# A change to a kernel

A Trainium2 kernel in Tile. Each change is traced through the code before it is run; then its result is given, and at the end why.

## The inputs

From the reference program:

~~~python
D_MODEL = 2048
BATCH = 1
SEQ = 256
DEPTH = 2
N_A = DEPTH // 2
N_B = DEPTH - N_A
POOL_WINDOWS = (2, 4, 8, 16)
N_POOL_GROUPS = len(POOL_WINDOWS)
POOL_GROUP_DIM = D_MODEL // N_POOL_GROUPS
QK_NOPE_DIM = 128
QK_ROPE_DIM = 64
V_HEAD_DIM = 128
N_HEADS = D_MODEL // V_HEAD_DIM
KV_LORA_RANK = D_MODEL // 4
Q_LORA_RANK = ((1536 * D_MODEL // 7168 + 127) // 128) * 128
Q_HEAD_DIM = QK_NOPE_DIM + QK_ROPE_DIM
SM_SCALE = Q_HEAD_DIM ** -0.5
ROPE_THETA = 10000.0
Q_BLOCK = 128
FFN_DIM = ((8 * D_MODEL // 3 + 255) // 256) * 256
N_MOD = 6
EPS = 1e-6
kernel_name = "yoco_pool_mla_adaln_trunk"
_drawn_inputs = setup_inputs
def setup_inputs(seed: int = 0) -> dict:
    key = jax.random.key(seed)
    ks = jax.random.split(key, 32)
    f32 = jnp.float32
    def nrm(k, shape, std):
        return jax.random.normal(k, shape, f32) * std
    def gain(k, shape):
        return 1.0 + 0.02 * jax.random.normal(k, shape, f32)
    D, F, H = D_MODEL, FFN_DIM, N_HEADS
    positions = (jax.random.randint(ks[2], (BATCH, 1), 0, 1024, dtype=jnp.int32)
                 + jnp.arange(SEQ, dtype=jnp.int32)[None, :])
    return {
        "x": nrm(ks[0], (BATCH, SEQ, D), 1.0),
        "c": nrm(ks[1], (BATCH, D), 1.0),
        "positions": positions,
        "mod_w": nrm(ks[3], (DEPTH, D, N_MOD * D), 0.5 * D ** -0.5),
        "mod_b": nrm(ks[4], (DEPTH, N_MOD * D), 0.02),
        "norm_mix": gain(ks[5], (DEPTH, D)),
        "norm_ffn": gain(ks[6], (DEPTH, D)),
        "pool_w": nrm(ks[7], (N_A, N_POOL_GROUPS, POOL_GROUP_DIM, POOL_GROUP_DIM), POOL_GROUP_DIM ** -0.5),
        "pool_scale": gain(ks[8], (N_A, D)),
        "kv_mod_w": nrm(ks[9], (D, 2 * D), 0.5 * D ** -0.5),
        "kv_mod_b": nrm(ks[10], (2 * D,), 0.02),
        "kv_in_norm": gain(ks[11], (D,)),
        "w_dkv": nrm(ks[12], (D, KV_LORA_RANK), D ** -0.5),
        "kv_norm": gain(ks[13], (KV_LORA_RANK,)),
        "w_uk": nrm(ks[14], (KV_LORA_RANK, H * QK_NOPE_DIM), KV_LORA_RANK ** -0.5),
        "w_uv": nrm(ks[15], (KV_LORA_RANK, H * V_HEAD_DIM), KV_LORA_RANK ** -0.5),
        "w_kr": nrm(ks[16], (D, QK_ROPE_DIM), D ** -0.5),
        "w_dq": nrm(ks[17], (N_B, D, Q_LORA_RANK), D ** -0.5),
        "q_norm": gain(ks[18], (N_B, Q_LORA_RANK)),
        "w_uq": nrm(ks[19], (N_B, Q_LORA_RANK, H * Q_HEAD_DIM), Q_LORA_RANK ** -0.5),
        "w_o": nrm(ks[20], (N_B, H * V_HEAD_DIM, D), (H * V_HEAD_DIM) ** -0.5),
        "ffn_gate": nrm(ks[21], (DEPTH, D, F), D ** -0.5),
        "ffn_up": nrm(ks[22], (DEPTH, D, F), D ** -0.5),
        "ffn_down": nrm(ks[23], (DEPTH, F, D), F ** -0.5),
        "final_norm": gain(ks[24], (D,)),
    }
def setup_inputs(seed=0):
    import zlib
    import numpy as np
    out = dict(_drawn_inputs(seed))
    spreads = {}
    factors = {'norm_mix': 8.0,
     'norm_ffn': 6.677,
     'pool_scale': 8.0,
     'kv_mod_b': 8.0,
     'kv_in_norm': 26.648,
     'kv_norm': 33.003,
     'q_norm': 26.88,
     'final_norm': 8.107}
    for name, (base, spread) in spreads.items():
        noise = np.random.default_rng([zlib.crc32(name.encode()), seed]).standard_normal(out[name].shape)
        drawn = base * np.exp(spread * noise) if base else spread * noise
        out[name] = __import__('jax').numpy.asarray(drawn.astype(out[name].dtype))
    for name, factor in factors.items():
        out[name] = (out[name] * factor).astype(out[name].dtype)
    return out
~~~

## The kernel

This version passes the check below. Parts that the changes do not touch are left out, as marked.

~~~python
from contextlib import ExitStack, nullcontext
import numpy as np
import concourse.bass as bass
import concourse.tile as tile
from concourse import mybir
from concourse._compat import with_exitstack
F32 = mybir.dt.float32
F32R = mybir.dt.float32r
I32 = mybir.dt.int32
BF16 = mybir.dt.bfloat16
AF = mybir.ActivationFunctionType
ALU = mybir.AluOpType
AX = mybir.AxisListType
P = 128
T = 256
NT = T // P
D = 2048
KD = D // P
CH = 512
ND = D // CH
F = 5632
NF = F // CH
# ... lines 23 to 26 left out
HALF = ROPE // 2
QH = NOPE + ROPE
LORA = 512
KL = LORA // P
KO = H * NOPE // CH
SCALE = QH ** -0.5
EPS = 1e-6
WINDOWS = (2, 4, 8, 16)
NEG = -1e30
MAGIC = 12582912.0
STRIP = 32
NSTRIP = P // STRIP
C_ID = 0
C_MASK = C_ID + P
C_SWAP = C_MASK + P
C_FREQ = C_SWAP + P
# ... lines 43 to 50 stand in the diff
BEGUN = 6
ASIDE = 5
FFN0_UNITS, MLA_UNITS, HEAD_UNITS, WO_UNITS, FFN1_UNITS = 95, 6, 16, 8, 60
LATE, MLA_LATE, WO_LATE = 3, 9, 3
FOLD_WAIT, GATE_WAIT = 2, 1
V_NM, V_NF, V_KVIN, V_KVN, V_QN, V_PS, V_END = 0, 32, 64, 80, 84, 88, 104
def shape_constants():
    con = np.zeros((P, C_END), np.float32)
    con[:, C_ID:C_ID + P] = np.eye(P, dtype=np.float32)
    q = np.arange(P)
    con[:, C_MASK:C_MASK + P] = np.where(q[None, :] <= q[:, None], 0.0, NEG)
    con[q, C_SWAP + (q ^ HALF)] = 1.0
    freq = (10000.0 ** (-np.arange(0, ROPE, 2, dtype=np.float64) / ROPE)).astype(np.float32)
    con[:, C_FREQ] = freq[q % HALF]
    con[:, C_FOLD:C_FOLD + P] = q[:, None] % 32 == q[None, :] % 32
# ... lines 66 to 72 stand in the diff
        lag = t[None, :] - t[:, None]
        cnt = np.minimum(t + 1, w).astype(np.float32)
        full = np.where((lag >= 0) & (lag < w), np.float32(1.0) / cnt[None, :], np.float32(0.0))
        full = (full - np.eye(T, dtype=np.float32)).astype(np.float32)
        band[:, g, :T] = full[:P]
        band[:, g, T:] = full[P:, P:]
    return con, band.reshape(P, -1)
@with_exitstack
def tile_trunk(ctx: ExitStack, tc: tile.TileContext, a: dict, out: bass.AP):
    nc = tc.nc
    sync, act, dve, pe, pool = nc.sync, nc.scalar, nc.vector, nc.tensor, nc.gpsimd
    const = ctx.enter_context(tc.tile_pool(name="const", bufs=1))
    work = ctx.enter_context(tc.tile_pool(name="work", bufs=1))
    psum = ctx.enter_context(tc.tile_pool(name="psum", bufs=8, space=bass.MemoryType.PSUM))
    dram = ctx.enter_context(tc.tile_pool(name="dram", bufs=1, space=bass.MemoryType.DRAM))
    n_names = [0]
    def nm(s):
        n_names[0] += 1
        return f"{s}_{n_names[0]}"
    def raw_t(shape, dt=F32):
        return work.tile(shape, dt, tag="raw", bufs=6, name=nm("raw"))
    def hl_t(shape, dt=F32R):
        return work.tile(shape, dt, tag="hl", bufs=6, name=nm("hl"))
    def act_t(shape, dt=F32R):
        return work.tile(shape, dt, tag="act", bufs=8, name=nm("act"))
    def t2k(shape, dt=F32):
        return work.tile(shape, dt, tag="t2k", bufs=7, name=nm("t2k"))
    def small(shape, dt=F32, bufs=4):
        return work.tile(shape, dt, tag="sm", bufs=bufs, name=nm("sm"))
    def gate_t(shape, dt=F32):
        return work.tile(shape, dt, tag="gate", bufs=1, name=nm("gate"))
    def ps_t():
        return psum.tile([P, CH], F32, tag="ps", name=nm("ps"))
    x = const.tile([P, NT, D], F32, name="x")
    xn = [act_t([P, D], F32) for _ in range(NT)]
    con = const.tile([P, C_END], F32, name="con")
    ident = con[:, C_ID:C_ID + P]
    mask = con[:, C_MASK:C_MASK + P]
    swap = con[:, C_SWAP:C_SWAP + P]
    fold = con[:, C_FOLD:C_FOLD + P]
    crow = t2k([KD, P])
    vrows = t2k([V_END, P])
    brows = t2k([5 * KD, P])
    def load_x(tok):
        sync.dma_start(xn[tok], a["x"][0, tok * P:(tok + 1) * P, :])
    def load_rows(first, name, pattern, **sizes):
        src = a[name].rearrange(pattern, q=P)
        sync.dma_start(vrows[first:first + src.shape[0]], src)
# ... lines 121 to 128 stand in the diff
    load_ahead()
    load_rows(V_NM, "norm_mix", "l (r q) -> (l r) q")
    load_ahead()
    load_rows(V_NF, "norm_ffn", "l (r q) -> (l r) q")
    load_rows(V_KVIN, "kv_in_norm", "(r q) -> r q")
    load_x(1)
    load_rows(V_KVN, "kv_norm", "(r q) -> r q")
    load_ahead()
    load_rows(V_QN, "q_norm", "l (r q) -> (l r) q")
    load_rows(V_PS, "pool_scale", "l (r q) -> (l r) q")
    load_ahead()
    sync.dma_start(brows, a["mod_b"][0, :5 * D].rearrange("(r q) -> r q", q=P))
    band = hl_t([P, len(WINDOWS), BAND_W], F32)
    sync.dma_start(band, a["band"].rearrange("p (g n) -> p g n", g=len(WINDOWS)))
    load_ahead()
    ones_r = const.tile([P, P], F32R, name="ones")
    ones = t2k([P, P])
    pool.memset(ones, 1.0)
    act.activation(ones_r, ones, AF.Copy)
    ones = ones_r.bitcast(F32)
    mhalf = const.tile([P, NT], F32, name="mhalf")
    pool.memset(mhalf, -0.5)
    front = work.tile([P, KD * (STRIP + 7) + STRIP], F32, tag="acc", bufs=2, name="front")
    s_strip = front[:, :KD * STRIP].rearrange("p (k m) -> p k m", m=STRIP)
    one_strip = front[:, KD * (STRIP + 7):]
# ... lines 154 to 160 left out
    s_col = const.tile([P, KD], F32, name="s_col")
    act.activation(s_col, cps[:, :KD], AF.Silu)
    dve.tensor_copy(s_strip[:, :, 0], s_col)
    vcol = const.tile([P, V_PS], F32, name="vcol")
    def vectors():
# ... lines 166 to 171 left out
        for i in range(5):
            dve.tensor_scalar(out=bcol[:, i], in0=bps[:, i * KD:(i + 1) * KD], scalar1=1.0 if i in (1, 4) else 0.0,
                              scalar2=None, op0=ALU.add)
    cols = const.tile([P, 10, KD], F32, name="cols")
    class Part:
        def __init__(self, w, b, done):
            self.w, self.b, self.done, self.kt = w, b, done, 0
        def unit(self):
            if self.kt == 0:
                self.acc = work.tile([P, D], F32, tag="acc", bufs=2, name=nm("acc"))
                pool.memset(self.acc, 0.0)
                sync.dma_start(self.acc[0:1, :], self.b)
            r = raw_t([P, D])
            sync.dma_start(r, self.w[self.kt * P:(self.kt + 1) * P, :])
            self.add(r)
            self.kt += 1
            if self.kt == KD:
                self.done(self.acc)
        def add(self, r):
            dve.scalar_tensor_tensor(out=self.acc, in0=r, scalar=s_col[:, self.kt:self.kt + 1],
# ... lines 192 to 205 stand in the diff
        def use(self, r):
            last = self.kt + self.rows == KD
# ... lines 208 to 221 stand in the diff
        def sum(self, weights, r, last):
            first = self.bank is None
# ... lines 224 to 240 stand in the diff
        def unit(self):
            pick = slice(self.col, self.col + CH)
            if self.kt == 0:
                self.acc = work.tile([P, 2, CH], F32, tag="acc", bufs=2, name=nm("acc"))
                pool.memset(self.acc, 0.0)
                sync.dma_start(self.acc[0:1], self.b.rearrange("o (i n) -> o i n", i=2)[:, :, pick])
            r = raw_t([P, 2, 2, CH])
            rows = self.w[self.kt * P:(self.kt + 2) * P, :].rearrange("(k p) (i n) -> p k i n", p=P, i=2)
            for k in range(2):
                sync.dma_start(r[:, k], rows[:, k, :, pick])
            for k in range(2):
# ... lines 252 to 257 stand in the diff
    def folded(acc, n, fin):
        tr = raw_t([P, n])
        dve.transpose(tr, acc)
        part = acc[:, :n // 32]
        dve.tensor_reduce(out=part, in_=tr.rearrange("p (b j) -> p b j", j=32), axis=AX.X, op=ALU.add)
        def finish():
            pt = ps_t()
            pe.matmul(pt[:, :n // 32], lhsT=fold, rhs=part, start=True, stop=True)
            v = pt[:, :n // 32].rearrange("p (k r) -> p k r", r=4)
            for r in range(4):
                rows = slice(32 * r, 32 * r + 32)
                fin(v[rows, :, r], rows)
        pending.append((FOLD_WAIT, finish))
    def to_cols_folded(fin):
        return lambda acc: folded(acc, D, fin)
    def shift_to(i):
        return to_cols_folded(lambda pt, rows: dve.tensor_copy(cols[rows, i, :], pt))
    def scale_to(i, g):
        return to_cols_folded(lambda pt, rows: dve.scalar_tensor_tensor(
            out=cols[rows, i, :], in0=pt, scalar=1.0, in1=vcol[rows, g:g + KD], op0=ALU.add, op1=ALU.mult))
    gates = {}
    def gate_to(name):
        def done(acc):
            hi, lo = gate_t([P, D], F32R), work.tile([P, D], F32R, tag="acc", bufs=2, name=nm("acc"))
            act.activation(hi, acc, AF.Copy)
            dve.tensor_tensor(out=lo, in0=acc, in1=hi.bitcast(F32), op=ALU.subtract)
            def finish():
                banks = [ps_t() for _ in range(ND)]
                for j in range(ND):
                    js = slice(j * CH, (j + 1) * CH)
                    pe.matmul(banks[j], lhsT=ones_r, rhs=hi[:, js], start=True, stop=False)
                    pe.matmul(banks[j], lhsT=ones_r, rhs=lo[:, js], start=False, stop=True)
                gates[name] = gate_t([P, D])
                for j in range(ND):
                    act.activation(gates[name][:, j * CH:(j + 1) * CH], banks[j], AF.Copy)
            pending.append((GATE_WAIT, finish))
        return done
    def mod_part(l, i, done):
        cs = slice(i * D, (i + 1) * D)
        return Part(a["mod_w"][l][:, cs], a["mod_b"][l:l + 1, cs], done)
    def kv_part(i, done):
        cs = slice(i * D, (i + 1) * D)
        return Part(a["kv_mod_w"][:, cs], a["kv_mod_b"][None, cs], done)
    C_SM0, C_AM0, C_SF0, C_AF0, C_SKV, C_AKV, C_SM1, C_AM1, C_SF1, C_AF1 = range(10)
    background = []
    def push(part, units=KD):
        background.extend([part] * units)
    def pump(n):
        for _ in range(min(n, len(background))):
            background.pop(0).unit()
    rate, credit, goal = [0.0], [0.0], [10 ** 6]
    held = [False]
    def hold():
        held[0] = True
    def release(left, units):
        held[0] = False
# ... lines 314 to 325 left out
    def flush(*ins):
        todo = [f for wait, f in pending if wait == 0 or not ins]
        pending[:] = [(wait - 1, f) for wait, f in pending if wait and ins]
# ... lines 329 to 333 left out
    def split(r, shape):
        tick()
        hi, lo = hl_t(shape), hl_t(shape)
        with tc.high_priority(offset=100):
            hi_ins = act.activation(hi, r, AF.Copy)
        with tc.high_priority(offset=100):
            lo_ins = dve.tensor_tensor(out=lo, in0=r, in1=hi.bitcast(F32), op=ALU.subtract)
        flush(hi_ins, lo_ins)
        return hi, lo
    early, w_load = {}, [None]
    def w_unit(src):
        if repr(src) in early:
            return early.pop(repr(src))
        shape = [P, KL, src.shape[1]]
        r = raw_t(shape)
        w_load[0] = sync.dma_start(r, src.rearrange("(k p) n -> p k n", p=P))
# ... lines 350 to 360 stand in the diff
        for u in range(len(tiles)):
            hi, lo = w_unit(src[u * CH:(u + 1) * CH, :])
            proj_unit(banks, tiles[u], hi, lo, u == 0, u == len(tiles) - 1)
        return banks
    ssq = [None]
    def stat_start():
        ssq[0] = work.tile([P, NT, ND], F32, tag="ssq", bufs=2, name=nm("ssq"))
    def stat_piece(tok, j, src=None):
        junk = work.tile([P, CH], BF16, tag="junk", bufs=1, name=nm("junk"))
        src = x[:, tok, :] if src is None else src
        act.activation(junk, src[:, j * CH:(j + 1) * CH], AF.Square, accum_out=ssq[0][:, tok, j:j + 1])
    def rsqrt_mean(dst, ss, n):
        v = small([P, NT])
        dve.tensor_scalar(out=v, in0=ss, scalar1=1.0 / n, scalar2=EPS, op0=ALU.mult, op1=ALU.add)
        pool.tensor_tensor(out=dst, in0=v, in1=mhalf, op=ALU.pow)
    def stat_finish():
        with tc.high_priority(offset=2000):
            ss = small([P, NT])
            dve.tensor_reduce(out=ss, in_=ssq[0], axis=AX.X, op=ALU.add)
            rstd = work.tile([P, NT], F32, tag="rstd", bufs=2, name=nm("rstd"))
            rsqrt_mean(rstd, ss, D)
        return rstd
    def scaled(rstd, j, pressing=False):
        pieces = []
        for tok in range(NT):
            xr = t2k([P, CH])
            piece, scale = x[:, tok, j * CH:(j + 1) * CH], rstd[:, tok:tok + 1]
# ... lines 388 to 394 left out
    def turned_pieces(pieces):
        pts = []
        for h2 in range(2):
            pt = ps_t().rearrange("p (k t) -> p k t", k=2)
# ... lines 399 to 405 left out
    def modulated(pts, j, c_scale, c_shift):
        flush()
        t_ = act_t([P, 2, KL, T])
        with urgent() if j == 0 else nullcontext():
            for k in range(KL):
                scale, bias = (cols[:, i, j * KL + k:j * KL + k + 1] for i in (c_scale, c_shift))
                full = t2k([P, T])
# ... lines 413 to 427 left out
    aside = {}
    def stream_aside(l):
        if l == 0:
            return
        aside[l] = dram.tile([P, NT, D], F32, name=nm("aside"))
        with tc.issue_after(w_load[0].ins):
            sync.dma_start(aside[l], x)
    class StreamEnd:
        def __init__(self, l, gate):
            self.gate = gate
            self.parts = [act_t([P, D], F32) for _ in range(NT)]
            for tok in range(NT):
                sync.dma_start(self.parts[tok], aside[l][:, tok])
            self.fn = None
            if l == DEPTH - 1:
                self.fn = act_t([P, D], F32)
                sync.dma_start(self.fn, a["final_norm"][None, :].to_broadcast([P, D]))
            for j in range(ND):
                js = slice(j * CH, (j + 1) * CH)
                for tok in range(NT):
                    part, piece = self.parts[tok][:, js], x[:, tok, js]
                    dve.tensor_tensor(out=piece, in0=piece, in1=gate[:, js], op=ALU.mult)
                    dve.tensor_tensor(out=part, in0=piece, in1=part, op=ALU.add)
        def piece(self, bank, tok, j):
            js = slice(j * CH, (j + 1) * CH)
            part, piece = self.parts[tok][:, js], x[:, tok, js]
            with urgent():
# ... lines 455 to 457 left out
                if self.fn:
                    dve.tensor_tensor(out=part, in0=piece, in1=self.fn[:, js], op=ALU.mult)
        def finish(self, tok):
            rstd = stat_finish_of(tok)
            for half in range(2):
                part = self.parts[tok][:, half * D // 2:(half + 1) * D // 2]
                if half == 0:
                    act.activation(part, part, AF.Copy, scale=rstd)
                else:
                    dve.tensor_scalar(out=part, in0=part, scalar1=rstd, scalar2=None, op0=ALU.mult)
                sync.dma_start(out[0, tok * P:(tok + 1) * P, half * D // 2:(half + 1) * D // 2], part)
    def add_gated(bank, g, tok, j):
        js = slice(j * CH, (j + 1) * CH)
        t_ = t2k([P, CH])
        with urgent():
            dve.tensor_tensor(out=t_, in0=bank, in1=g[:, js], op=ALU.mult)
            dve.tensor_tensor(out=x[:, tok, js], in0=x[:, tok, js], in1=t_, op=ALU.add)
            stat_piece(tok, j)
    GATE, UP = range(2)
    def ffn_weights(l):
# ... lines 478 to 484 stand in the diff
            hi, lo = w_unit(self.w[j * CH:(j + 1) * CH, :])
# ... lines 486 to 494 stand in the diff
                if j == 0:
                    act.activation(part, banks[tok], AF.Copy)
                else:
                    dve.tensor_tensor(out=part, in0=banks[tok], in1=part, op=ALU.add)
        def result(self):
            return [self.banks[tok] if self.held else self.part[:, tok, :] for tok in range(NT)]
    def begin(l, chunks, held):
        begun = {}
        for c in chunks:
            begun[c] = [Begun(w, c, c in held) for w in ffn_weights(l)[:2]]
            if c not in held:
                shape = [P, 2, NT, CH]
                both = gate_t(shape) if c == 1 else act_t(shape, F32)
                for i in range(2):
                    begun[c][i].part = both[:, i]
        return begun
    def ffn(l, hT, gate_name, begun, then):
        wd = ffn_weights(l)[2]
# ... lines 513 to 518 left out
        def transposed(c):
            m = act_t([P, 2, KL, T])
            for tok in range(NT):
                pt = ps_t()
# ... lines 523 to 529 left out
        def down(i):
            g = GROUPS[i]
            last = g[-1] == NF - 1
# ... lines 533 to 536 left out
            for j in range(ND):
                js = slice(j * CH, (j + 1) * CH)
                banks = [ps_t() for _ in range(NT)]
                if last and j == ND - 1:
                    hold()
                if last and j == ND - 1 and l == DEPTH - 1:
                    weights = [w_unit(wd[c * CH:(c + 1) * CH, js]) for c in g]
# ... lines 544 to 549 left out
                for c in g:
                    hi, lo = w_unit(wd[c * CH:(c + 1) * CH, js])
# ... lines 552 to 578 left out
    def rope_tables():
# ... lines 580 to 585 left out
        parts, rest = [], two_pi
# ... lines 587 to 592 left out
        for unit in (65536.0, 1.0):
# ... lines 594 to 597 left out
        angc = t2k([P, T])
        dve.tensor_scalar(out=angc, in0=ang, scalar1=float(np.pi / 2), scalar2=None, op0=ALU.add)
        dve.tensor_scalar(out=kk, in0=angc, scalar1=float(np.pi), scalar2=-two_pi, op0=ALU.is_gt, op1=ALU.mult)
        dve.tensor_tensor(out=angc, in0=angc, in1=kk, op=ALU.add)
        for t_ in (ang, angc):
            dve.tensor_scalar(out=t_, in0=t_, scalar1=3.1415925, scalar2=-3.1415925, op0=ALU.min, op1=ALU.max)
        act.activation(cos_t, angc, AF.Sin)
        act.activation(sin_t, ang, AF.Sin)
        dve.tensor_scalar(out=sin_t, in0=sin_t, scalar1=con[:, C_SIGN:C_SIGN + 1], scalar2=None, op0=ALU.mult)
    def rope_start(bank):
        t_ = t2k([P, 2, T])
        act.activation(t_[:, 0, :], bank, AF.Copy)
        return t_
    def rope_end(t_, dsts):
        pt = ps_t()
        pe.matmul(pt[:, :T], lhsT=swap, rhs=t_[:, 0, :], start=True, stop=True)
        dve.tensor_tensor(out=t_[:, 1, :], in0=pt[:, :T], in1=sin_t, op=ALU.mult)
        dve.tensor_tensor(out=t_[:, 0, :], in0=t_[:, 0, :], in1=cos_t, op=ALU.mult)
        for rows, dst in dsts:
            dve.tensor_tensor(out=dst, in0=t_[rows, 0, :], in1=t_[rows, 1, :], op=ALU.add)
# ... lines 618 to 639 stand in the diff
                todo = KD // 2 if j + 1 >= ND - late else 0
                for n, (c, which) in enumerate((c, w) for c in begun for w in (GATE, UP)):
                    if n == 2 * len(begun) - 1:
                        hT.append(hidden(j + 1, pieces))
                    begun[c][which].block(j, hT[j])
                    if n == 2 * len(begun) - 5:
                        pieces = ahead(j + 1)
                    if todo:
                        pump(1)
# ... lines 649 to 663 stand in the diff
    block = Strips(3, True, block_cols)
    pooled, flat, wp, norm = {}, {}, {}, {}
    def pool_half(g, h2):
        if h2 == 0:
            norm[g] = []
            for tok in range(NT):
                n_ = t2k([P, CH])
                dve.tensor_scalar(out=n_, in0=xn[tok][:, g * CH:(g + 1) * CH], scalar1=rstd[:, tok:tok + 1], scalar2=None,
                                  op0=ALU.mult)
                norm[g].append(n_)
            pt = ps_t()
            pe.matmul(pt[:, :T], lhsT=ones, rhs=band[:, g, :T], start=True, stop=False)
            pe.matmul(pt[:, P:T], lhsT=ones, rhs=band[:, g, T:], start=False, stop=True)
            dve.tensor_copy(flat_all[:, g, :], pt[:, :T])
        pt = ps_t().rearrange("p (k t) -> p k t", k=2)
        for i in range(2):
            for tok in range(NT):
                ks = slice(g * CH + (2 * h2 + i) * P, g * CH + (2 * h2 + i + 1) * P)
                pe.transpose(pt[:, i, tok * P:(tok + 1) * P], xn[tok][:, ks], ident)
        act.activation(xT[:, g * KL + 2 * h2:g * KL + 2 * h2 + 2, :], pt, AF.Copy)
        pt = ps_t().rearrange("p (k t) -> p k t", k=2)
# ... lines 685 to 688 left out
        act.activation(pool_all[g // 2][:, g % 2, 2 * h2:2 * h2 + 2, :], pt, AF.Copy)
    def load_pool_w(g):
        wp[g] = act_t([P, KL, CH], F32)
        sync.dma_start(wp[g], a["pool_w"][0, g].rearrange("(k p) n -> p k n", p=P))
    def pool_modulate(g):
        for k in range(KL):
            kt = g * KL + k
            sh = t2k([P, T])
            act.activation(sh, flat_all[:, g, :], AF.Copy, scale=cols[:, C_SM0, kt:kt + 1])
            d_ = pool_all[g // 2][:, g % 2, k, :]
            dve.scalar_tensor_tensor(out=d_, in0=d_, scalar=cols[:, C_AM0, kt:kt + 1], in1=sh, op0=ALU.mult, op1=ALU.add)
    mixed = {}
    ysum = [t_.rearrange("p (g k t) -> p g k t", g=2, k=KL) for t_ in xn]
    def pool_product(g, n):
        if n % 2 == 0:
            mixed[g] = ps_t().rearrange("p (n t) -> p n t", n=2)
        ns = slice(n * P, (n + 1) * P)
        for k in range(KL):
            pe.matmul(mixed[g][:, n % 2, :], lhsT=wp[g][:, k, ns], rhs=pool_all[g // 2][:, g % 2, k, :],
# ... lines 708 to 735 stand in the diff
    def turn_back(g):
        for tok in range(NT):
            pt = ps_t()
            for k in range(KL):
                pe.transpose(pt[:, k * P:(k + 1) * P], xT[:, g * KL + k, tok * P:(tok + 1) * P], ident)
            dve.tensor_copy(back[tok][:, g * CH:(g + 1) * CH], pt)
# ... lines 742 to 758 stand in the diff
            act.activation(t_[:, 0, k, :], full, AF.Copy)
            mod_ins[0] = dve.tensor_tensor(out=t_[:, 1, k, :], in0=full, in1=t_[:, 0, k, :].bitcast(F32),
                                           op=ALU.subtract)
        return t_
# ... lines 763 to 770 stand in the diff
        then(6 + i, pool_half, i // 2, i % 2)
    then(16, rope_tables)
    for g in range(ND):
# ... lines 774 to 786 stand in the diff
        back = [t_.rearrange("p g k t -> p (g k t)") for t_ in pool_all]
        stat_start()
        for tok in range(NT):
            for j in range(ND):
                stat_piece(tok, j, xn[tok])
# ... lines 792 to 806 stand in the diff
    push(kv_part(0, shift_to(C_SKV)))
    push(kv_part(1, scale_to(C_AKV, V_KVIN)))
    push(mod_part(1, 0, shift_to(C_SM1)))
    push(mod_part(1, 1, scale_to(C_AM1, V_NM + KD)))
    push(mod_part(1, 2, gate_to("mla")))
    for j in range(ND):
        push(sf_block(1, j, C_SF1, C_AF1), KD // 2)
    push(mod_part(1, 5, gate_to("ffn1")))
    n_ffn1, n_blocks, n_mix = KD, KD // 2, KD
    n_late = n_ffn1 + LATE * n_blocks
    n_all = n_ffn1 + ND * n_blocks + n_mix
    hT, begun = start_ffn(0, first, hidden_T, lambda j, parts: halves_T(j, parts), ND - 1)
    plan(n_all + MLA_LATE, FFN0_UNITS)
    def then_attention():
        w_early(a["w_dkv"][0:CH, :])
    rstd = ffn(0, hT, "ffn0", begun, then_attention)
# ... lines 823 to 825 left out
    with tc.issue_after(mod_ins[0].ins):
        release(n_all, MLA_UNITS)
        ckv = [ps_t() for _ in range(NT)]
        for j in range(ND):
# ... lines 830 to 834 left out
            hi, lo = w_unit(a["w_dkv"][j * CH:(j + 1) * CH, :])
# ... lines 836 to 854 left out
        for tok in range(NT):
# ... lines 856 to 859 left out
        t_ = act_t([P, 2, KL, T])
        nat = []
        for tok in range(NT):
# ... lines 863 to 865 left out
        for h2, pt in enumerate(turned_pieces(nat)):
# ... lines 867 to 875 left out
    def keys_values(g):
# ... lines 877 to 880 left out
        hi, lo = w_unit(a["w_uk"][:, gs])
        head_T(kT, KG, lambda h, k: hi[:, k, h * P:(h + 1) * P], lambda h, k: lo[:, k, h * P:(h + 1) * P], ckvT)
        vb = proj(a["w_uv"][:, gs], [ckvT])
        for tok in range(NT):
            act.activation(v[:, tok, :], vb[tok], AF.Copy)
        return kT, v
    def head_T(dst, n, wh, wl, t_):
        for h0 in range(0, n, 2):
            pt = ps_t().rearrange("p (h t) -> p h t", h=2)
# ... lines 890 to 915 left out
        hi, lo = w_unit(a["w_dq"][0][j * CH:(j + 1) * CH, :])
# ... lines 917 to 951 left out
        t_ = rope_start(qb[:, :T])
# ... lines 953 to 1011 left out
        hi, lo = w_unit(w_o[u * CH:(u + 1) * CH, 0:CH])
        proj_unit(ob, oT[u], hi, lo, u == 0, u == KO - 1)
    late = None
# ... lines 1015 to 1029 left out
        late = probs
# ... lines 1031 to 1041 left out
        for tok in range(NT):
            add_gated(ob[tok], gates["mla"], tok, j)
    rstd = stat_finish()
    hT, begun = start_ffn(1, modulated(turned_pieces(scaled(rstd, 0, True)), 0, C_AF1, C_SF1),
                          lambda j: scaled(rstd, j),
                          lambda j, pieces: modulated(turned_pieces(pieces), j, C_AF1, C_SF1), LATE)
# ... lines 1048 to 1056 left out
    con, band = shape_constants()
# ... lines 1058 to 1067 left out
~~~

## The check

Each version is built for the chip and then run in the instruction-level simulator with its race detector on. The run must end, and the outputs must be finite and agree with the reference within bounds. A version can fail by a data race, a semaphore race, a deadlock, NaN or inf, wrong values, a read of memory that it has not written, or a refusal by the build. The simulator fills memory that was never written with NaN and refuses most reads of bytes that still belong to an earlier tile. Tile gives a tile its slot at its first write; tiles of one tag take their slots in the order in which the code first writes them, while other ready work may be reordered; a deadlock over slots is found when the kernel is built. The race detector takes semaphore waits and drains, with what follows from them, as order. Queue order serves between TensorE's matmuls and transposes, except in the row-tile case below; on another engine it does not order a compute instruction's write after an earlier compute instruction's read, whatever the distance. It also counts as data races, when nothing orders them, two engines on one PSUM bank and 32-partition quadrant, reads included; two matmuls from different row tiles of one tiling mode into one bank and quadrant; and two Pool instructions in which different Q7 cores both read or both write the same 16 partitions, the cores being counted from each operand's start partition. A wait on an engine's compute instruction covers its earlier compute instructions. Most reads of SBUF or PSUM bytes last written under another tensor's name are refused, padding included.

## Change 1, to the kernel above

~~~diff
--- before.py
+++ after.py
@@ -43,8 +43,8 @@
 C_SIGN = C_FREQ + 1
 C_FOLD = C_SIGN + 1
 C_SEL = C_FOLD + P
-C_PAIR = C_SEL + NSTRIP
-C_END = C_PAIR + 2
+C_ALL = C_SEL + NSTRIP
+C_END = C_ALL + 1
 BAND_W = T + P
 FFN_STEPS = "p0 p1 t0 p2 t1 p3 t2 p4 p5 d0 t3 t4 p6 t5 d1 p7 t6 p8 t7 p9 t8 d2 p10 t9 t10 d3".split()
 GROUPS = ([0, 1, 2], [3, 4, 5], [6, 7, 8], [9, 10])
@@ -66,7 +66,7 @@
     con[:, C_SIGN] = np.where(q % ROPE < HALF, -1.0, 1.0)
     for i in range(NSTRIP):
         con[i * STRIP, C_SEL + i] = 1.0
-        con[i * STRIP, C_PAIR + i % 2] = 1.0
+        con[i * STRIP, C_ALL] = 1.0
     band = np.zeros((P, len(WINDOWS), BAND_W), np.float32)
     t = np.arange(T)
     for g, w in enumerate(WINDOWS):
@@ -121,8 +121,8 @@
     ahead = []
     def load_ahead():
         kt = len(ahead)
-        ahead.append(raw_t([P, 1, NSTRIP, CH]))
-        sync.dma_start(ahead[kt].rearrange("p k i n -> p (k i n)"), a["mod_w"][0, kt * P:(kt + 1) * P, :D])
+        ahead.append(raw_t([P, NSTRIP, CH]))
+        sync.dma_start(ahead[kt].rearrange("p i n -> p (i n)"), a["mod_w"][0, kt * P:(kt + 1) * P, :D])
     load_x(0)
     sync.dma_start(crow, a["c"].rearrange("b (r q) -> (b r) q", q=P))
     sync.dma_start(con, a["con"])
@@ -192,14 +192,16 @@
                                      in1=self.acc, op0=ALU.mult, op1=ALU.add)
     class Strips:
         def __init__(self, i, pair, done, aside=()):
-            self.aside, self.acc, self.bank = aside, None, None
-            self.n, self.rows, self.done, self.kt = (2, 2, done, 0) if pair else (NSTRIP, 1, done, 0)
-            w = a["mod_w"][0][:, i * D:(i + self.rows) * D]
-            self.w = w.rearrange("(k p) (i n) -> p k i n", p=P, i=2)[:, :, :, :CH] if pair else                 w.rearrange("(k p) (i n) -> p k i n", p=P, i=NSTRIP)
+            self.aside, self.acc, self.bank, self.done, self.kt = aside, None, None, done, 0
+            self.rows = NSTRIP if pair else 1
+            w = a["mod_w"][0][:, i * D:(i + 1 + pair) * D]
+            self.w = w.rearrange("(k p) (i n) -> p k i n", p=P, i=2)[:, :, :, :CH // 2] if pair else \
+                w.rearrange("(k p) (i n) -> p k i n", p=P, i=NSTRIP)
         def load(self):
-            r = raw_t([P, self.rows, self.n, CH])
+            r = raw_t([P, NSTRIP, CH])
             for k in range(self.rows):
-                sync.dma_start(r[:, k], self.w[:, self.kt + k])
+                dst = r[:, k].rearrange("p (i n) -> p i n", i=2) if self.rows > 1 else r
+                sync.dma_start(dst, self.w[:, self.kt + k])
             return r
         def unit(self):
             self.use(self.load())
@@ -208,14 +210,14 @@
             if self.kt in self.aside:
                 s_ = s_col[:, self.kt:self.kt + 1]
                 if self.acc is None:
-                    self.acc = work.tile([P, 1, NSTRIP, CH], F32, tag="acc", bufs=2, name=nm("acc"))
+                    self.acc = work.tile([P, NSTRIP, CH], F32, tag="acc", bufs=2, name=nm("acc"))
                     dve.tensor_scalar(out=self.acc, in0=r, scalar1=s_, scalar2=None, op0=ALU.mult)
                 else:
                     dve.scalar_tensor_tensor(out=self.acc, in0=r, scalar=s_, in1=self.acc, op0=ALU.mult, op1=ALU.add)
             else:
-                self.sum(lambda k: s_strip[:, self.kt + k, :], r, last and self.acc is None)
+                self.sum(lambda m: s_strip[:, self.kt + m % self.rows, :], r, last and self.acc is None)
             if last and self.acc is not None:
-                self.sum(lambda k: one_strip, self.acc, True)
+                self.sum(lambda m: one_strip, self.acc, True)
             self.kt += self.rows
             if self.kt == KD:
                 self.done(self.columns())
@@ -224,17 +226,15 @@
             if first:
                 self.bank = ps_t()
             for m in range(NSTRIP):
-                k, i = m // self.n, m % self.n
-                pe.matmul(self.bank[m * STRIP:(m + 1) * STRIP, :], lhsT=weights(k), rhs=r[:, k, i, :], start=first, stop=last)
+                pe.matmul(self.bank[m * STRIP:(m + 1) * STRIP, :], lhsT=weights(m), rhs=r[:, m], start=first, stop=last)
         def columns(self):
             rows = t2k([P, CH])
             act.activation(rows, self.bank, AF.Copy)
-            pick = con[:, C_SEL:C_SEL + NSTRIP] if self.rows == 1 else con[:, C_PAIR:C_PAIR + 2]
-            pt = ps_t()
+            pick = con[:, C_SEL:C_SEL + NSTRIP] if self.rows == 1 else con[:, C_ALL:C_ALL + 1]
+            n, pt = pick.shape[1], ps_t()
             for b in range(KL):
-                pe.matmul(pt[:, b * self.n:(b + 1) * self.n], lhsT=rows[:, b * P:(b + 1) * P], rhs=pick, start=True,
-                          stop=True)
-            return pt[:, :KL * self.n].rearrange("p (b i) -> p i b", i=self.n)
+                pe.matmul(pt[:, b * n:(b + 1) * n], lhsT=rows[:, b * P:(b + 1) * P], rhs=pick, start=True, stop=True)
+            return pt[:, :KL * n].rearrange("p (b i) -> p i b", i=n)
     class BlockPart:
         def __init__(self, w, b, col, done):
             self.w, self.b, self.col, self.done, self.kt = w, b, col, done, 0
@@ -252,6 +252,24 @@
                 dve.scalar_tensor_tensor(out=self.acc, in0=r[:, k], scalar=s_col[:, self.kt + k:self.kt + k + 1],
                                          in1=self.acc, op0=ALU.mult, op1=ALU.add)
             self.kt += 2
+            if self.kt == KD:
+                self.done(self.acc)
+    class HalfPart:
+        def __init__(self, w, b, col, done):
+            self.w = w.rearrange("(k p) (i n) -> p k i n", p=P, i=2)[:, :, :, col:col + CH // 2]
+            self.b, self.done, self.kt = b.rearrange("o (i n) -> o i n", i=2)[:, :, col:col + CH // 2], done, 0
+        def unit(self):
+            if self.kt == 0:
+                self.acc = work.tile([P, 2, CH // 2], F32, tag="acc", bufs=2, name=nm("acc"))
+                pool.memset(self.acc, 0.0)
+                sync.dma_start(self.acc[0:1], self.b)
+            r = raw_t([P, KL, 2, CH // 2])
+            for k in range(KL):
+                sync.dma_start(r[:, k], self.w[:, self.kt + k])
+            for k in range(KL):
+                dve.scalar_tensor_tensor(out=self.acc, in0=r[:, k], scalar=s_col[:, self.kt + k:self.kt + k + 1],
+                                         in1=self.acc, op0=ALU.mult, op1=ALU.add)
+            self.kt += KL
             if self.kt == KD:
                 self.done(self.acc)
     pending = []
@@ -350,11 +368,12 @@
         return split(r, shape)
     def w_early(src):
         early[repr(src)] = w_unit(src)
-    def proj_unit(banks, t_, hi, lo, first, last, toks=range(NT)):
+    def proj_unit(banks, t_, hi, lo, first, last, toks=range(NT), k0=0):
         for part in [[tok] for tok in toks] if last else [toks]:
-            order = [(w, i, k, tok) for w, i in ((hi, 0), (hi, 1), (lo, 0)) for k in range(KL) for tok in part]
+            order = [(w, i, k, tok) for w, i in ((hi, 0), (hi, 1), (lo, 0)) for k in range(hi.shape[1])
+                     for tok in part]
             for n, (w, i, k, tok) in enumerate(order):
-                pe.matmul(banks[tok], lhsT=t_[:, i, k, tok * P:(tok + 1) * P], rhs=w[:, k, :],
+                pe.matmul(banks[tok], lhsT=t_[:, i, k0 + k, tok * P:(tok + 1) * P], rhs=w[:, k, :],
                           start=first and n < len(part), stop=last and n >= len(order) - len(part))
     def proj(src, tiles):
         banks = [ps_t() for _ in range(NT)]
@@ -478,7 +497,7 @@
         return a["ffn_gate"][l], a["ffn_up"][l], a["ffn_down"][l]
     class Begun:
         def __init__(self, w, c, held):
-            self.w, self.c, self.held, self.part = w[:, c * CH:(c + 1) * CH], c, held, None
+            self.w, self.c, self.held, self.part, self.later = w[:, c * CH:(c + 1) * CH], c, held, None, 0
         def block(self, j, t_):
             if not self.held or j == 0:
                 self.banks = [ps_t() for _ in range(NT)]
@@ -486,9 +505,16 @@
             ends = not self.held
             proj_unit(self.banks, t_, hi, lo, ends or j == 0, ends or j == ND - 1)
             if not self.held:
-                pending.append((0, lambda banks=self.banks: self.gather(banks, j)))
+                pending.append((0, lambda banks=self.banks: self.gather(banks, j + self.later)))
                 if j == ND - 1:
                     flush()
+        def half(self, h, t_, hi, lo):
+            if not self.held or h == 0:
+                self.banks = [ps_t() for _ in range(NT)]
+            ends = not self.held
+            proj_unit(self.banks, t_, hi, lo, ends or h == 0, ends, k0=h * KL // 2)
+            if not self.held:
+                pending.append((0, lambda banks=self.banks: self.gather(banks, h)))
         def gather(self, banks, j):
             for tok in range(NT):
                 part = self.part[:, tok, :]
@@ -618,22 +644,26 @@
     xT = x.rearrange("p t d -> p (t d)").rearrange("p (k t) -> p k t", t=T)
     krT = const.tile([P, 2, T], F32, name="krT")
     rstd_b = krT[:, 0, :]
-    def sf_block(l, j, cshift, cscale):
-        g0 = V_NF + l * KD + j * KL
-        kt = slice(j * KL, (j + 1) * KL)
+    def sf_block(l, j, cshift, cscale, half=False):
+        kt = slice(j * KL + (KL // 2 if half else 0), (j + 1) * KL)
+        n = kt.stop - kt.start
         def fin(v, rows):
-            dve.tensor_copy(cols[rows, cshift, kt], v[:, :KL])
-            dve.scalar_tensor_tensor(out=cols[rows, cscale, kt], in0=v[:, KL:], scalar=1.0,
-                                     in1=vcol[rows, g0:g0 + KL], op0=ALU.add, op1=ALU.mult)
+            dve.tensor_copy(cols[rows, cshift, kt], v[:, :n])
+            dve.scalar_tensor_tensor(out=cols[rows, cscale, kt], in0=v[:, n:], scalar=1.0,
+                                     in1=vcol[rows, V_NF + l * KD + kt.start:V_NF + l * KD + kt.stop], op0=ALU.add,
+                                     op1=ALU.mult)
         def done(acc):
-            folded(acc.rearrange("p i n -> p (i n)"), 2 * CH, fin)
+            folded(acc.rearrange("p i n -> p (i n)"), 2 * n * P, fin)
         cs = slice(3 * D, 5 * D)
-        return BlockPart(a["mod_w"][l][:, cs], a["mod_b"][l:l + 1, cs], j * CH, done)
+        part = HalfPart if half else BlockPart
+        return part(a["mod_w"][l][:, cs], a["mod_b"][l:l + 1, cs], kt.start * P, done)
     def start_ffn(l, first, ahead, hidden, late):
         begun = begin(l, range(BEGUN), (0,))
         hT = [first]
         with tc.issue_after(mod_ins[0].ins):
-            for j in range(ND - 1):
+            if l == 0:
+                hT.append(first_halves(begun, first))
+            for j in range(l == 0, ND - 1):
                 if l == 0 and j == 1:
                     for tok in range(NT):
                         sync.dma_start(aside[0][:, tok], back[tok])
@@ -649,15 +679,42 @@
                         todo -= 1
                 pump(todo)
         return hT, begun
+    def half_unit(c, h):
+        shape = [P, 2, KL // 2, CH]
+        r = raw_t(shape)
+        for i, w in enumerate(ffn_weights(0)[:2]):
+            rows = w[h * CH // 2:(h + 1) * CH // 2, c * CH:(c + 1) * CH]
+            w_load[0] = sync.dma_start(r[:, i], rows.rearrange("(k p) n -> p k n", p=P))
+        return r, shape
+    FIRST_PUMPS = (1, 1, 1, 1, 1, 2), (2, 2, 1, 0, 0, 0)
+    def first_halves(begun, t_):
+        for h in range(2):
+            for c in begun:
+                if h == 0 and c == BEGUN - 1:
+                    halves_T(0, hidden_T(0, 1), 1, t_)
+                if h == 1 and c == BEGUN - 1:
+                    after = halves_T(1, ahead)
+                hi, lo = first_unit if h + c == 0 else split(*half_unit(c, h))
+                for i in range(2):
+                    begun[c][i].half(h, t_, hi[:, i], lo[:, i])
+                if h == 0 and c < 2:
+                    turn_back(2 + c)
+                if h == 1 and c == BEGUN - 3:
+                    ahead = hidden_T(1)
+                pump(FIRST_PUMPS[h][c])
+        for c in begun:
+            for b in begun[c]:
+                b.later = 1
+        return after
     def with_bias(dst, v, i, factor=None):
-        kt = slice(0, v.shape[1] * KL)
-        col = lambda t_: t_[:, kt].rearrange("p (i b) -> p i b", b=KL)
+        n = v.shape[1] * v.shape[2]
+        col = lambda t_: t_[:, :n].rearrange("p (i b) -> p i b", b=v.shape[2])
         dve.tensor_tensor(out=col(dst), in0=v, in1=col(bcol[:, i]), op=ALU.add)
         if factor is not None:
             dve.tensor_tensor(out=col(dst), in0=col(dst), in1=col(factor), op=ALU.mult)
     def block_cols(v):
-        with_bias(cols[:, C_SF0, :], v[:, 0:1], 3)
-        with_bias(cols[:, C_AF0, :], v[:, 1:2], 4, vcol[:, V_NF:V_NF + KD])
+        with_bias(cols[:, C_SF0, :], v[:, :, :2], 3)
+        with_bias(cols[:, C_AF0, :], v[:, :, 2:], 4, vcol[:, V_NF:V_NF + KD])
     shift = Strips(0, False, lambda v: with_bias(cols[:, C_SM0, :], v, 0))
     scale = Strips(1, False, lambda v: with_bias(cols[:, C_AM0, :], v, 1, vcol[:, V_NM:V_NM + KD]))
     gate = Strips(2, False, lambda v: with_bias(gm_col, v, 2, ps_col), range(0, KD - 2, 2))
@@ -708,28 +765,22 @@
                       start=k == 0, stop=k == KL - 1)
         if n % 2 == 1:
             act.activation(ysum[g // 2][:, g % 2, n - 1:n + 1, :], mixed[g], AF.Copy)
+    squares = {}
     def mix_in(g):
         for h2 in range(2):
             for k in range(2 * h2, 2 * h2 + 2):
                 kt = g * KL + k
                 dve.scalar_tensor_tensor(out=xT[:, kt, :], in0=ysum[g // 2][:, g % 2, k, :], scalar=gm_col[:, kt:kt + 1],
                                          in1=xT[:, kt, :], op0=ALU.mult, op1=ALU.add)
-            pair = xT[:, g * KL + 2 * h2:g * KL + 2 * h2 + 2, :]
-            if g + h2 == 0:
-                act.activation(squares, pair, AF.Square)
-            else:
-                sq = t2k([P, 2, T])
-                act.activation(sq, pair, AF.Square)
-                late.append(lambda sq=sq: dve.tensor_tensor(out=squares, in0=squares, in1=sq, op=ALU.add))
-                if len(late) > 1:
-                    late.pop(0)()
-    late = []
-    def norm_sums():
-        late.pop()()
-        for tok in range(NT):
-            for k in range(2):
-                pe.matmul(total[:, tok:tok + 1], lhsT=squares[:, k, tok * P:(tok + 1) * P], rhs=ones[:, 0:1],
-                          start=tok + k == 0, stop=tok + k == 2)
+            sq = t2k([P, 2, T])
+            act.activation(sq, xT[:, g * KL + 2 * h2:g * KL + 2 * h2 + 2, :], AF.Square)
+            squares[g, h2] = sq
+    def norm_sums(g):
+        for k in range(KL):
+            for tok in range(NT):
+                pe.matmul(total[:, tok:tok + 1], lhsT=squares[g, k // 2][:, k % 2, tok * P:(tok + 1) * P],
+                          rhs=ones[:, 0:1], start=g + k + tok == 0, stop=g == ND - 1 and k == KL - 1 and tok == NT - 1)
+    def norm_finish():
         rsqrt_mean(rstd_x1, total[:, :NT], D)
         for tok in range(NT):
             dve.tensor_scalar(out=diag[:, tok, :], in0=ident, scalar1=rstd_x1[:, tok:tok + 1], scalar2=None, op0=ALU.mult)
@@ -742,17 +793,18 @@
     def norm_spread():
         pe.matmul(total[:, T:], lhsT=ones, rhs=diag.rearrange("p t q -> p (t q)"), start=True, stop=True)
         act.activation(rstd_b, total[:, T:], AF.Copy)
-    def hidden_T(j):
+    def hidden_T(j, h=None):
         parts = []
-        for k in range(KL):
+        for k in range(KL) if h is None else range(h * 2, h * 2 + 2):
             if k % 2 == 0:
                 both = t2k([P, 2, T])
             dve.tensor_tensor(out=both[:, k % 2, :], in0=xT[:, j * KL + k, :], in1=rstd_b, op=ALU.mult)
             parts.append(both[:, k % 2, :])
         return parts
-    def halves_T(j, parts):
-        t_ = act_t([P, 2, KL, T])
-        for k, full in enumerate(parts):
+    def halves_T(j, parts, h=0, t_=None):
+        t_ = act_t([P, 2, KL, T]) if t_ is None else t_
+        for n, full in enumerate(parts):
+            k = n + h * 2
             kt = j * KL + k
             scale, bias = (cols[:, i, kt:kt + 1] for i in (C_AF0, C_SF0))
             act.activation(full, full, AF.Identity, scale=scale, bias=bias)
@@ -763,8 +815,7 @@
     after = {}
     def then(n, f, *args):
         after.setdefault(n, []).append((f, args))
-    first = []
-    units = [shift] * KD + [scale] * KD + [gate] * KD + [block] * (KD // 2)
+    units = [shift] * KD + [scale] * KD + [gate] * KD + [block] * (KD // NSTRIP)
     n_mix, n_block = 2 * KD, 3 * KD
     then(0, vectors)
     for i in range(2 * ND):
@@ -774,13 +825,9 @@
         then(n_mix - 8 + 2 * g, load_pool_w, g)
         then(n_mix - 1 + 3 * g - (g > 0), pool_modulate, g)
         for q in range(4):
-            then(n_mix + 1 + 4 * g + q, pool_product, g, q)
-        then(n_block - (g < ND - 1), mix_in, g)
-        then(n_block + 1 + g, turn_back, g)
-    then(n_block + 3, norm_sums)
-    then(n_block + 5, norm_spread)
-    then(n_block + 5, lambda: first.append(hidden_T(0)))
-    then(n_block + 4, lambda: w_early(ffn_weights(0)[GATE][0:CH, 0:CH]))
+            then(min(n_mix + 4 * g + q, n_block - 2), pool_product, g, q)
+        then(n_block - 1, mix_in, g)
+        then(n_block + g, norm_sums, g)
     with tc.manual_schedule():
         flat_all = hl_t([P, len(WINDOWS), T], F32)
         pool_all = [act_t([P, 2, KL, T], F32) for _ in range(2)]
@@ -792,15 +839,25 @@
         rstd = stat_finish()
         for n, part in enumerate(units):
             if n == n_block - 1:
-                squares, diag, total, rstd_x1 = t2k([P, 2, T]), t2k([P, NT, P]), ps_t(), small([P, NT])
+                diag, total, rstd_x1 = t2k([P, NT, P]), ps_t(), small([P, NT])
+            if n == n_block + 2:
+                r, shape = half_unit(0, 0)
             if n < len(ahead):
                 part.use(ahead[n])
             else:
                 part.unit()
             for f, args in after.get(n, ()):
                 f(*args)
-        first = halves_T(0, first[0])
+        norm_finish()
+        hi, lo = first_unit = hl_t(shape), hl_t(shape)
+        act.activation(hi, r, AF.Copy)
+        norm_spread()
+        first = halves_T(0, hidden_T(0, 0))
+        dve.tensor_tensor(out=lo, in0=r, in1=hi.bitcast(F32), op=ALU.subtract)
+        for g in range(2):
+            turn_back(g)
     aside[0] = dram.tile([P, NT, D], F32, name=nm("aside"))
+    push(sf_block(0, 0, C_SF0, C_AF0, True), KD // KL)
     for j in range(1, ND):
         push(sf_block(0, j, C_SF0, C_AF0), KD // 2)
     push(mod_part(0, 5, gate_to("ffn0")))
~~~

### Trace

**Step 1. The hunks in order.**
- Constants: `C_PAIR` (2 columns) becomes `C_ALL` (1 column), holding 1.0 at rows 0, 32, 64, 96.
- `load_ahead`: raw tiles become `[P, NSTRIP, CH]`.
- `Strips`: pair mode takes four k-tiles per unit and 256 columns each of shift and scale. It touches tag "raw", one PSUM bank and `s_strip`.
- `sum`/`columns`: matmul indices by `m`; `pick` has 4 columns or 1.
- `HalfPart`: new background part, tags "acc" and "raw".
- `proj_unit`: gains `k0` and takes its k count from `hi.shape[1]`.
- `Begun`: `later`, and a new `half`.
- `sf_block`: `half=True` covers column tiles 2 and 3.
- `start_ffn`, `half_unit`, `FIRST_PUMPS`, `first_halves`: FFN chunk row 0 is done in two halves for l == 0.
- `with_bias`/`block_cols`: the strip block writes only two columns of `cols`.
- `mix_in`/`norm_sums`: eight square tiles in tag "t2k", summed in PSUM `total`.
- `hidden_T`/`halves_T`: take a half index and an existing tile.
- Schedule lists, the tail of the manual section, and the push of the half block.

**Step 2. Constants and pair strips.** `C_END` shrinks by one and no printed line still names `C_PAIR`. In pair mode `self.w[:, self.kt + k]` is [128, 2, 256], and `dst`, a view of `r[:, k]` (512 elements), has the same shape. At kt=0, m=0..3 use k-tiles 0..3; at kt=4, tiles 4..7; at kt=12, tiles 12..15, and `last` is 12+4==16. Strip m therefore holds a partial sum over its own k-tiles, and `pick` with four ones adds the strips. In single mode `m % 1` is 0 and strip m is column chunk m. Each strip's `start` clears its own quadrant only, by the Trainium skill's PSUM page, so the strips do not disturb one another.

**Step 3. What the strip block writes.** `n` is 1, so `columns` returns [128, 1, 4]: two shift tiles, two scale tiles. `v[:, :, :2]` and `v[:, :, 2:]` are [128, 1, 2], and `with_bias` slices `[:, :2]`. So `cols[:, C_SF0, 0:2]` and `cols[:, C_AF0, 0:2]` are written. Columns 2 and 3, which the older block also filled, now have one writer left: the half block.

**Step 4. HalfPart arithmetic.** `kt.start` is 2, so `col` is 256 and the slice is 256:512 of both halves. Four units of four k-tiles reach KD=16; `push(..., KD // KL)` gives four. A raw tile is 4·2·256·4 = 8 KiB, equal to the older ones. `folded` receives 512 columns, giving 16 sums per partition; `v[rows, :, r]` is [32, 4], and `v[:, :2]`, `v[:, 2:]` go to `cols[rows, ., 2:4]`. The values are right. What remains open is when they are written.

**Step 5. Squares and slots.** `mix_in` for all four g runs after unit 47 and makes eight "t2k" tiles, with `bufs=7`. Does the eighth lock up? It needs the first square's release, by `norm_sums(0)` after unit 48. Those matmuls need only squares (0,0) and (0,1), and on PE they follow unit 48's matmuls, which need a raw load and a bank, not the eighth square. So there is no data cycle. Whether `manual_schedule` permits a slot to be freed by an instruction later in the text but on another engine is not shown; this stays a possibility only. In `total`, the single `start` clears the bank's bits; column 1's first matmul then finds its bit clear and overwrites. The sums are right.

**Step 6. The half units.** `half_unit` loads [128, 2, 2, 512]; `hi[:, i]` is [128, 2, 512], so `proj_unit` runs k=0..1 with `k0` 0, then 2. For the held chunk 0, `start` comes at h=0 only, and `ends or h == 0` closes with `last=False` in `half`, because later blocks continue the bank. Non-held chunks copy at h=0 and add at h=1, and the later gathers, whose j is 1 or more, add too. This holds. At h=0 only tiles k=0,1 of `t_` are read, and `halves_T(0, hidden_T(0, 0))` wrote them with columns 0 and 1 of `cols`.

**Step 7. When are columns 2 and 3 ready?** The reader is `halves_T(0, hidden_T(0, 1), 1, t_)` at h=0, c=5, before that trip's `split`. It takes `kt` = 2 and 3, with `scale, bias = (cols[:, i, kt:kt + 1] for i in (C_AF0, C_SF0))`.

The writer is `finish`, queued by `pending.append((FOLD_WAIT, finish))` with a wait of 2. `flush(*ins)` runs only entries whose wait is 0 and lowers the others by one. Trips of h=0 with `FIRST_PUMPS[0]` = (1, 1, 1, 1, 1, 2):
- c=0: `first_unit`, no split; pump unit 1, kt=4.
- c=1: split; unit 2, kt=8.
- c=2: split; unit 3, kt=12.
- c=3: split; unit 4, kt=16, `done`, pending wait 2.
- c=4: split flushes, wait becomes 1; the pump starts `sf_block(0, 1)`.
- c=5: `halves_T` is traced, with `finish` still pending at 1.

`finish` runs at the split of h=1, c=0: the c=5 split takes it to 0, the next one runs it.

**Step 8. Could something else run it earlier?** `turn_back`, `hidden_T`, `halves_T` and `half` as printed contain no `flush`; `half` appends only gathers. `tick()` in `split` is left out, but `rate` and `credit` start at 0.0 and the visible `plan(...)` comes after `start_ffn`, so the printed lines show no extra pump. The unseen body of `tick` is the only doubt.

For contrast, the ordinary loop pumps its eighth unit at n=7; splits at n=8, 9 and 10 bring the wait to 1, to 0, and run the entry, just before `hidden` at n=11. Three splits are needed; here there is one.

**Step 9. The second half has the same trouble.** The eight units of `sf_block(0, 1)` take pumps 1 (c=4), 2 (c=5), then 2, 2, 1 in h=1, ending at c=2. Splits at c=3 and c=4 leave the wait at 0, unrun, when `halves_T(1, ahead)` is traced at c=5. It reads columns 4..7 too early as well.

**Step 10. Consequence.** Tile derives its order from the traced accesses, so a read traced before the write is ordered before it, not after; this is no race. `cols` is a `const` tile with its own bytes, and nothing earlier writes columns 2 and 3 of these two rows. The ScalarE read takes never-written bytes, which the simulator fills with NaN.

**Step 11. Weighing.** The unwritten read of `cols[:, C_AF0, 2:3]` is certain on every schedule if `tick` pumps nothing at rate 0. The eighth "t2k" tile is only a possible build deadlock. The forecast is a read of never-written memory.

Verdict before the run: it reads memory that it has not written, or goes out of bounds (chance of passing: 5 in 100).

### Result

The version read memory that it had not written, or went out of bounds.

~~~text
RuntimeError: Attempt to read data for sbuf tensor cols_112 (id: 25) accessed memory that's uninitialized
~~~

## Trying a fix

Step 7 found this fault: `cols_112` is the `cols` tile, whose columns 2 and 3 are read while `finish` is still pending; step 9 shows it again for columns 4 to 7. Three splits must separate each block's last unit from c=5, so `FIRST_PUMPS` must run units earlier.

~~~diff
--- before.py
+++ after.py
@@ -687,5 +687,5 @@
             w_load[0] = sync.dma_start(r[:, i], rows.rearrange("(k p) n -> p k n", p=P))
         return r, shape
-    FIRST_PUMPS = (1, 1, 1, 1, 1, 2), (2, 2, 1, 0, 0, 0)
+    FIRST_PUMPS = (2, 2, 1, 1, 1, 1), (2, 2, 0, 0, 0, 0)
     def first_halves(begun, t_):
         for h in range(2):
~~~

The half block ends at h=0, c=1, and `sf_block(0, 1)` at h=1, c=1. Each `finish` then runs at its half's c=4 split, before the reader at c=5. The total stays 12 units, so later blocks keep their places. Both folds ask for a PSUM bank beside four held and four ungathered ones, as the failing version's folds did when it built. Left-out `tick` and faults hidden by the early stop remain the risks. Chance of passing: 81 in 100.

The patched version passed the check.

The run confirms that with both `FIRST_PUMPS` rows changed nothing unwritten is read and the outputs agree; it did not take place on a chip, and neither row was tested alone. The patch cures the fault: both writers are now traced before their readers. The halves and all 12 units are kept, only drawn in earlier trips. That `tick` adds no pump remains an inference from left-out lines.

## Why change 1 failed

The rule is that of `flush`: with `FOLD_WAIT` 2 an entry runs on the third split after it is queued, unless a `flush()` without arguments, of which `first_halves` has none, runs it sooner. Tile orders by the traced accesses, so a read written before its writer stays before it. Before the change the strip block filled all four columns of each row itself, and the ordinary loop left three splits before `hidden`. A chip (not run) would take whatever bytes `cols` held as scale and bias, hence be harmed.

The trace in hindsight. Step 7 decided it; its split count recomputes: one split before the read, where three are needed. Step 8's contrast holds too: units end at n=7, splits n=8, 9 and 10 run the entry, `hidden` comes at n=11.

Step 6 misplaces one argument: in `half`, `ends or h == 0` is passed as `first`, and `last` is `ends`, which is False for the held chunk.

Step 9 names a second fault, which recounts: 1+2+2+2+1 = 8 units end at h=1, c=2, leaving wait 0 unrun at c=5. The patched version lacks it: 1+1+1+1 units in h=0 from c=2 on and 2+2 in h=1 make 8, which end at c=1, and the c=4 split runs the entry. The failing run stopped at one read and does not show this second one by itself.

Step 5's doubt about the eighth "t2k" square is settled: the patched version keeps those lines and builds. Step 8 rested on the left-out body of `tick`; the results agree with no extra pump.

To carry over. When a producer is queued behind a countdown of later calls, and a change moves its consumer or thins the pumping, count the calls between the last producing unit and the traced read; check also who else still writes the columns that a narrowed writer gave up.
